# A change to a kernel

A Trainium2 kernel in raw Bass. Each change is traced through the code before it is run; then its result is given, and at the end why.

## The inputs

From the reference program:

~~~python
D_MODEL = 1024
BATCH = 1
SEQ = 256
DEPTH = 2
GRID_W = 64
CTX_LEN = 256
HEAD_DIM = 64
RW_HEADS = 8
RW_DIM = RW_HEADS * HEAD_DIM
LORA_W = 64
LORA_A = 64
LORA_V = 32
LORA_G = 128
ATT_HEADS = 8
KV_HEADS = 2
GROUP = ATT_HEADS // KV_HEADS
ATT_DIM = ATT_HEADS * HEAD_DIM
KV_DIM = KV_HEADS * HEAD_DIM
WINDOW = 128
BLOCK_Q = 128
SPAN = BLOCK_Q + 2 * WINDOW
ATT_SCALE = HEAD_DIM ** -0.5
ROPE_THETA = 10000.0
RW_IN = 3 * RW_DIM + LORA_W + LORA_A + LORA_G
ATT_IN = ATT_DIM + 2 * KV_DIM
N_IN = RW_IN + ATT_IN + 2 * D_MODEL
RW_SPLITS = [RW_DIM, 2 * RW_DIM, 3 * RW_DIM, 3 * RW_DIM + LORA_W, 3 * RW_DIM + LORA_W + LORA_A]
D_FF = 2816
N_EXPERTS = 8
TOP_K = 2
D_FF_EXPERT = 3584
N_DENSE = (DEPTH + 1) // 2
N_MOE = DEPTH // 2
N_VRES = DEPTH - 1
RMS_EPS = 1e-6
GN_EPS = 64e-5
NEG_INF = -1e30
kernel_name = 'hybrid_rwkv7_swa_moe_dit_block'
~~~

The reference program's inputs, by name, type and shape:

~~~text
x: float32 [1, 256, 1024]
c: float32 [1, 1024]
ctx: float32 [1, 256, 1024]
c_ctx: float32 [1024]
norm1: float32 [2, 1024]
norm2: float32 [2, 1024]
w_mod: float32 [2, 1024, 6144]
b_mod: float32 [2, 6144]
w_in: float32 [2, 1024, 4608]
tshift: float32 [2, 2, 1792]
w0: float32 [2, 2, 512]
w_decay_up: float32 [2, 2, 64, 512]
a0: float32 [2, 2, 512]
w_iclr_up: float32 [2, 2, 64, 512]
v0: float32 [1, 512]
w_vres_down: float32 [1, 1024, 32]
w_vres_up: float32 [1, 32, 512]
w_gate_up: float32 [2, 128, 512]
k_k: float32 [2, 512]
k_a: float32 [2, 512]
r_k: float32 [2, 8, 64]
lnx_g: float32 [2, 512]
lnx_b: float32 [2, 512]
q_norm: float32 [2, 64]
k_norm: float32 [2, 64]
sink: float32 [2, 8]
w_br_rwkv: float32 [2, 512, 1024]
w_br_attn: float32 [2, 512, 1024]
w_out: float32 [2, 1024, 1024]
ffn_gate: float32 [1, 1024, 2816]
ffn_up: float32 [1, 1024, 2816]
ffn_down: float32 [1, 2816, 1024]
router: float32 [1, 1024, 8]
moe_gate: float32 [1, 8, 1024, 3584]
moe_up: float32 [1, 8, 1024, 3584]
moe_down: float32 [1, 8, 3584, 1024]
~~~

## The kernel

This version passes the check below. Parts that the changes do not touch are left out, as marked.

~~~python
import numpy as np
import concourse.bass as bass
from concourse import mybir
from contextlib import ExitStack
P = 128
D = 1024
KT = D // P
CTX = LAT = 256
T = CTX + LAT
HD = 64
CH = 64
NCH = CTX // CH
# ... lines 13 to 39 left out
for _name, _w in [("ident", 128), ("strict", 256), ("incl", 256), ("level", 6 * 2 * 128), ("cos", 256), ("sin", 256), ("rot", 128),
                  ("bones", 128), ("bmean", 128), ("mean", 128), ("ones", 128), ("before", 128), ("amask", 512),
# ... lines 42 to 45 left out
def constants():
# ... lines 47 to 54 left out
    put("strict", np.stack([fwd, fwd.T], 1))
    put("incl", np.stack([fwd | (s == t), fwd.T | (s == t)], 1))
    lv = []
    for k in range(6):
        n = 1 << k
        m = (s // (2 * n) == t // (2 * n)) & ((s // n) % 2 == 0) & ((t // n) % 2 == 1)
        lv.append(np.stack([m, m.T], 1))
# ... lines 62 to 68 left out
    put("cos", np.tile(np.cos(ang).T, (2, 1)))
    put("sin", np.tile(np.sin(ang).T, (2, 1)))
# ... lines 71 to 80 left out
    put("mean", np.full((P, P), 1.0 / D))
# ... lines 82 to 93 left out
class Signal:
    def __init__(self, sem, name, book):
        self.sem, self.name, self.book, self.n = sem, name, book, 0
    def done(self, ins, *key):
        ins.then_inc(self.sem, 1)
        self.n += 1
        if key:
            self.book[(self.name,) + key] = self.n
# ... lines 102 to 105 left out
def build(nc, a, out, x_mid, vf_mid, h_mid, book):
# ... lines 107 to 113 left out
    with ctx:
        def sb(name, n, dt=f32):
            return ctx.enter_context(nc.sbuf_tensor(name, [P, n], dt))
# ... lines 117 to 120 left out
        nrm = sb("nrm", 32)
        rstd = sb("rstd", 512)
        csil = sb("csil", KT * 32)
        ctrl = sb("ctrl", 16, i32)
        small = sb("small", 256)
        tidx = sb("tidx", 16, u32)
        sizes = [("hbuf", KT * T), ("work", WORK), ("proj", 14 * T), ("yatt", NB * T), ("mw", 2304)]
        H_AT, W_AT, P_AT, Y_AT = (sum(n_ for _, n_ in sizes[:i]) for i in range(4))
        with ExitStack() as layers:
            hbuf, work, proj, yatt, mw = (layers.enter_context(nc.sbuf_tensor(n_, [P, w_], f32)) for n_, w_ in sizes)
        f32r = mybir.dt.float32r
        def over(*parts):
            made, at = {}, 0
            with ExitStack() as s:
                for name, place, n_ in parts:
                    if place > at:
                        s.enter_context(nc.sbuf_tensor("below_" + name, [P, place - at], f32))
# ... lines 138 to 141 left out
        R = over(("in_w", W_AT + 4096, 4 * BLOCK), ("in_h", W_AT + 10240, 12 * T), ("in_h2", W_AT + 17408, 4 * T), ("in_w2", Y_AT, 2 * BLOCK))
        R.update(over(("mo_h_lo", H_AT, KT * T), ("mo_m_lo", W_AT + 4096, KT * T), ("mo_w2", W_AT + 10240, 2 * BLOCK),
                      ("mo_h_hi", W_AT + 12288, KT * T), ("mo_w", W_AT + 16384, 3 * BLOCK), ("mo_w3", P_AT, BLOCK),
                      *((f"mo_m_hi{i}", P_AT + (3 + 3 * i) * T, 2 * T) for i in range(NB))))
        R.update(over(("gu_h_lo", H_AT, KT * T), ("gu_w2", W_AT + 17408, BLOCK), ("gu_h_hi", P_AT, KT * T),
                      ("gu_w", P_AT + KT * T, 3 * BLOCK), ("gu_w3", Y_AT, 2 * BLOCK)))
        sb("kept", KT * T + MOE_F32)
# ... lines 149 to 151 left out
        bank = [ctx.enter_context(nc.psum_tensor(f"bank{i}", [P, 512], f32)) for i in range(8)]
        def sem(name):
            return ctx.enter_context(nc.semaphore(name))
        pe_done = Signal(sem("pe_done"), "pe", book)
        act_done = Signal(sem("act_done"), "act", book)
        dve_done = Signal(sem("dve_done"), "dve", book)
        pool_done = Signal(sem("pool_done"), "pool", book)
        ring_full = [sem(f"ring_full{i}") for i in range(NS)]
        const_loaded, par_loaded, mw_loaded, x_loaded, c_loaded = (sem(n) for n in
                                                                   ("const_loaded", "par_loaded", "mw_loaded", "x_loaded", "c_loaded"))
        x_stored, vf_stored, vf_loaded, out_stored = (sem(n) for n in ("x_stored", "vf_stored", "vf_loaded", "out_stored"))
        h_stored, h_free, h_loaded = (sem(n) for n in ("h_stored", "h_free", "h_loaded"))
        X = {n: sem("moe_" + n) for n in ("key", "key2", "gat", "xg", "gt", "gtc", "silu", "act", "tr", "trc", "trl", "yc", "xl", "hi", "lo", "wused", "sc", "add", "zero")}
        def C(name, *dims):
            v = co[:, CO[name][0]:CO[name][1]]
            return v if not dims else v.rearrange("p (a b) -> p a b", a=dims[0])
        ident = C("ident")
        strict = C("strict", 2)
        incl = C("incl", 2)
        level = C("level", 12)
        amask = C("amask", 2)
# ... lines 173 to 175 left out
        def wk(off, n, *dims):
            v = work[:, off:off + n]
            if len(dims) == 1:
                return v.rearrange("p (a b) -> p a b", a=dims[0])
            if len(dims) == 2:
                return v.rearrange("p (a b c) -> p a b c", a=dims[0], b=dims[1])
            return v
        h3 = hbuf[:, :].rearrange("p (k t) -> p k t", k=KT)
        pr = proj[:, :].rearrange("p (k t) -> p k t", k=14)
        ya = yatt[:, :].rearrange("p (k t) -> p k t", k=NB)
        x3 = wk(0, 4096, KT)
# ... lines 187 to 226 left out
        def h_parts(stage, l, k):
            c0, nt = cols(l)
            at = slice(T * k, T * k + T)
            if stage == "mg":
                return R["mo_h_hi"][:, T * k:T * k + nt], R["mo_h_lo"][:, T * k + c0:T * k + c0 + nt]
            if stage == "wo":
                return R[f"mo_m_hi{k // 2}"][:, T * (k % 2):T * (k % 2) + nt], R["mo_m_lo"][:, T * k:T * k + nt]
            if stage == "in":
                return R["in_h"][:, at], R["in_h"][:, T * (KT + k):T * (KT + k) + T] if k < 4 else R["in_h2"][:, T * (k - 4):T * (k - 4) + T]
# ... lines 236 to 258 left out
        def mod_beside(place, i):
            if place == "proj":
# ... lines 261 to 267 left out
        soft = lambda u: small[:, 8 * (u % 3):8 * (u % 3) + 8]
# ... lines 269 to 281 left out
        def hb(off, n, *dims):
            v = hbuf[:, off:off + n]
# ... lines 284 to 313 left out
        def cols(l):
            return (0, T) if l == 0 else (CTX, LAT)
# ... lines 316 to 332 left out
        def _(sp):
# ... lines 334 to 361 left out
            sp.dma_start(out, x3[:, :, CTX:T]).then_inc(out_stored, 16)
            sp.wait_ge(out_stored, 16)
        @block.tensor
        def _(pe):
            seen = {}
            def need(sig, *key):
                n = sig.count(*key)
                if seen.get(sig.name, 0) < n:
                    seen[sig.name] = n
                    pe.wait_ge(sig.sem, n)
            def mm(o_, lhsT, rhs, start=True, stop=True, **kw):
                return pe.matmul(o_, lhsT, rhs, start=start, stop=stop, **kw)
# ... lines 374 to 380 left out
            def mod_rows(l, n):
                w = next_item()[:, :].rearrange("p (k c) -> p k c", k=KT)
                cs3 = csil[:, :].rearrange("p (k c) -> p k c", k=KT)
                before = (l, n - 1 if l == 0 and n >= 8 else n - 2)
                if before[1] >= 0:
                    need(dve_done, "modt", *before)
                for k in range(KT):
                    g = k % 4
                    ins = mm(mod_bank(l, n)[32 * g:32 * g + 32, :], cs3[:, k, :], w[:, k, :], start=(k < 4), stop=(k >= 4),
                             tile_position=(0, 32 * g), skip_group_check=True)
                pe_done.done(ins, "modrow", l, n)
                item_done()
            def split_product(o_, stage, l, i):
# ... lines 394 to 400 left out
                    mm(o_, wh[:, k, :], hh, start=(k == 0), stop=False)
                    mm(o_, wl[:, k, :], hh, start=False, stop=False)
                    ins = mm(o_, wh[:, k, :], hl, start=False, stop=(k == KT - 1))
                pe_done.done(ins, "used", stage, l, i)
                if what != "mg" and i % 4 == 3:
                    taken[0] += 1
            def mod_turn(l, n):
                need(act_done, "modrow", l, n)
                for j in range(4):
                    ins = mm(mod_bank(l, n)[:, 2 * j:2 * j + 2], mod_row(n)[:, 128 * j:128 * j + 128], C("sel"))
                pe_done.done(ins, "modt", l, n)
            def mod_step(place, i):
                starts, ends = mod_beside(place, i)
                if ends:
# ... lines 415 to 433 stand in the diff
                        if bi >= 4:
                            need(act_done, "proj", l, bi - 4)
                        else:
                            need(act_done, "rms1", l)
                        split_product(bank[bi % 4][:, :], "in", l, bi)
                        pe_done.mark("proj", l, bi)
                        i = norm_at(bi)
                        if i is not None:
                            need(act_done, "qsq", l, i)
                            if i >= 1:
                                need(act_done, "qrms", l, i - 1)
                            pe_done.done(mm(bank[4][:, :], C("bmean"), wk(3072 + 512 * (i % 2), 512)), "qms", l, i)
                        i = norm_at(bi - 1)
                        if i is not None:
# ... lines 448 to 450 left out
                            pe_done.done(mm(bank[5][:, 0:256], C("rot"), att[:, i, CTX:T]), "qrot", l, i)
                        if l == 0:
                            mod_step("proj", bi)
                for tb in range(4):
                    if tb == 0:
                        need(act_done, "proj", l, 19)
                        need(dve_done, "qrot", l, 4)
                    ins = pe.transpose(bank[4][:, 128 * tb:128 * tb + 128], att[:, 5, 128 * tb:128 * tb + 128], ident)
                pe_done.done(ins, "vtok", l)
# ... lines 460 to 462 left out
                def score(u):
# ... lines 464 to 472 left out
                    pe_done.done(ins, "score", l, u)
                def turn_probs(u):
# ... lines 475 to 480 left out
                    pe_done.done(ins, "pT", l, u)
                def times_values(u):
# ... lines 483 to 490 left out
                    pe_done.done(ins, "pv", l, u)
# ... lines 492 to 500 left out
                if l == 1:
                    pe.wait_ge(mw_loaded, 32)
                    need(act_done, "yatt", 1, NB - 1)
                    for k in range(KT):
                        ins = mm(bank[7][0:32, :], mvd[:, k, :], h3[:, k, :], start=(k == 0), stop=(k == KT - 1))
                    pe_done.done(ins, "vdown")
                    need(act_done, "vdown")
                    for b in range(NB):
                        if b >= 1:
                            need(act_done, "vsig", b - 1)
                        pe_done.done(mm(bank[7][:, :], mvu[0:32, P * b:P * b + P], rstd[0:32, :]), "vup", b)
                pe.wait_ge(mw_loaded, 16 * (l + 1))
                def head(jn, i):
                    _, b, q = jn
                    q0 = 256 * q
                    if i == 1:
                        need(act_done, "kksq", *jn)
                        pe_done.done(mm(bank[6][:, 256:512], C("bones"), j_sq), "kkss", *jn)
                    if i == 2:
# ... lines 520 to 524 left out
                        pe_done.done(ins, "lora", *jn)
                    if i == 4:
                        need(dve_done, "coef", *jn)
                        need(act_done, "sig", *jn)
                        pe_done.done(mm(bank[7][:, 0:256], C("bones"), j_rs), "coef", *jn)
                def post(jn, i):
# ... lines 531 to 533 left out
                    if i == 0:
                        need(act_done, "y", *jn)
                        pe_done.done(mm(bank[7][:, 0:256], C("bmean"), j_Y), "ymean", *jn)
                    if i == 1:
                        need(act_done, "ysq", *jn)
                        pe_done.done(mm(bank[7][:, 256:512], C("bmean"), j_sqp), "yvar", *jn)
                        pe_done.done(mm(bank[6][:, 0:256], mgate[:, P * b:P * b + P], pr[:, 1, 256 * q:256 * q + 256]), "gate", *jn)
# ... lines 541 to 547 left out
                for jn, prev, nxt in layer_jobs(l):
# ... lines 549 to 558 left out
                    for w_, src in enumerate((j_K, j_B)):
                        for s in range(8):
# ... lines 561 to 564 left out
                            if s % 2:
                                pe_done.done(ins, "gram", *jn, w_, s // 2)
                    n = 0
                    for src, m_ in ((j_K, 8), (j_B, 8), (j_v, 4)):
                        for g in range(m_ // 4):
# ... lines 570 to 575 left out
                            pe_done.done(ins, "tok", *jn, n)
                            n += 1
                    for lv in range(6):
                        for d in range(2):
                            need(pool_done, "um", *jn, lv, d)
                            if lv == 0:
                                for c in range(4):
                                    ins = pe.transpose(bank[3 * d][:, 128 * c:128 * c + 128], j_Um[:, 4 * d + c, :], ident)
                                pe_done.done(ins, "x", *jn, lv, d)
# ... lines 585 to 589 left out
                            pe_done.done(ins, "x", *jn, lv, d)
                        if lv == 0:
                            continue
                        for d in range(2):
# ... lines 594 to 601 left out
                            pe_done.done(ins, "mn", *jn, lv, d)
# ... lines 603 to 609 left out
                    for c in range(NCH):
                        for d in range(2):
# ... lines 612 to 619 left out
                            pe_done.done(mm(bank[3 * d][:, 0:128], j_kap[:, s, :], j_S[:, d, :], start=False), "R", *jn, c, d)
# ... lines 621 to 627 left out
                        for d in range(2):
# ... lines 629 to 631 left out
                            pe_done.done(mm(bank[3 * d][:, 128:256], j_N[:, s, :], j_R[:, d, :]), "U", *jn, c, d)
                        for d in range(2):
# ... lines 634 to 637 left out
                            pe_done.done(mm(bank[3 * d][:, 256:384], j_Bt[:, s, :], j_Un[:, d, :], start=False), "state", *jn, c, d)
                            if emit:
                                ins = mm(bank[6][:, 128 * ch:128 * ch + 128], j_Un[:, d, :], j_Qb[:, s, :], start=False,
                                         stop=(c == NCH - 1 and d == 1), skip_group_check=True)
                                pe_done.done(ins, "y", *jn, c, d)
# ... lines 643 to 647 left out
                for n in range(KT):
# ... lines 649 to 655 left out
                    for g in range(2):
# ... lines 657 to 659 left out
                        pe_done.done(ins, "mb", l, n, g)
# ... lines 661 to 671 left out
                for k in range(KT):
# ... lines 673 to 675 left out
                    ins = mm(bank[0][:, 0:nt], C("mean"), wk(12288 + 512 * k, nt), start=(k == 0), stop=(k == KT - 1))
                pe_done.done(ins, "ms2", l)
# ... lines 678 to 680 left out
                if l == 0:
                    need(act_done, "rms2", l)
                    for n in range(11):
# ... lines 684 to 689 left out
                        mod_step("ffn", n)
                    for n in range(KT):
# ... lines 692 to 694 left out
                        if n >= 2:
                            need(dve_done, "res2", n - 2)
                        for k in range(NFF):
                            ins = mm(bank[n % 2][:, :], w[:, k, :], wk(4096 + 512 * k, 512), start=(k == 0), stop=(k == NFF - 1))
                        pe_done.done(ins, "dn", n)
                        item_done()
                        mod_step("ffn", 11 + n)
                else:
                    w = next_item()[:, 0:64].rearrange("p (k e) -> p k e", k=KT)
                    for tb in range(2):
                        for k in range(KT):
                            ins = mm(bank[1][:, 8 * tb:8 * tb + 8], h3[:, k, CTX + P * tb:CTX + P * tb + P], w[:, k, :],
                                     start=(k == 0), stop=(k == KT - 1))
                    pe_done.done(ins, "logits")
                    item_done()
                    for tb in range(2):
                        for g in range(2):
                            for k in range(4):
                                ins = pe.transpose(bank[4 + 2 * tb + g][:, 128 * k:128 * k + 128],
                                                   h3[:, 4 * g + k, CTX + P * tb:CTX + P * tb + P], ident)
                            pe_done.done(ins, "htok", tb, g)
                    need(dve_done, "mask")
                    rmask = rt[:, 0:16].rearrange("p (t e) -> p t e", t=2)
                    mm(bank[0][:, 0:8], C("before"), rmask[:, 0, :]).then_inc(X["wused"], 1)
                    mm(bank[0][:, 8:16], C("before"), rmask[:, 1, :], stop=False).then_inc(X["wused"], 1)
                    mm(bank[0][:, 8:16], C("ones"), rmask[:, 0, :], start=False).then_inc(X["wused"], 1)
                    mm(bank[0][:, 16:24], C("ones"), rmask[:, 0, :], stop=False)
                    pe_done.done(mm(bank[0][:, 16:24], C("ones"), rmask[:, 1, :], start=False), "rank")
# ... lines 723 to 751 left out
                    with pe.Fori(0, jobs_here) as j:
                        pe.wait_ge(X["xl"], j * 2 + 2)
                        def transposes(c):
# ... lines 755 to 757 left out
                            else:
                                pe.wait_ge(X["add"], j * 4 + 1)
# ... lines 760 to 766 left out
                        for kind, c in order:
                            for half in range(2):
                                u = unit(kind, c, half)
                                if kind == "d" and half == 0:
                                    pe.wait_ge(X["trl"], j * EC + (c + 1))
                                    if c == 0:
                                        pe.wait_ge(X["add"], j * 4 + 4)
# ... lines 774 to 801 left out
                            if (kind, c) == ("d", EC - 2):
                                transposes(EC - 1)
                                gather(j + 1, 1)
                    scatter(jobs_here)
        @block.scalar
        def _(act):
            seen = {}
            def need(sig, *key):
                n = sig.count(*key)
                if seen.get(sig.name, 0) < n:
                    seen[sig.name] = n
                    act.wait_ge(sig.sem, n)
            def af(o_, i_, f, *key, **kw):
                act_done.done(act.activation(o_, i_, f, **kw), *key)
# ... lines 816 to 824 stand in the diff
            cs3 = csil[:, :].rearrange("p (k c) -> p k c", k=KT)
            af(cs3[:, :, 0:2], rstd[:, 0:16].rearrange("p (k c) -> p k c", k=KT), ACT.Silu, "csil")
            def mod_rows(l, n):
                need(pe_done, "modrow", l, n)
                if n >= 2:
                    need(pe_done, "modt", l, n - 2)
                af(mod_row(n), mod_bank(l, n)[:, :], ACT.Copy, "modrow", l, n)
            def mod_step(place, i):
                starts, _ = mod_beside(place, i)
                if starts:
                    mod_rows(*starts)
            def high_part(stage, l, i):
                if i >= blocks_of[stage]:
                    return
                j, place, _ = block_item(stage, l, i)
                if place == 0:
                    act.wait_ge(ring_full[j % NS], 16 * (j // NS + 1))
                if i >= DB:
                    need(pe_done, "used", stage, l, i - DB)
# ... lines 844 to 849 stand in the diff
                        af(h3[:, k, 0:CTX], h3[:, k, 0:CTX], ACT.Identity, "hctx", stage, l, k,
                           scale=nrm[:, 16 * i + 2 * k + 1:16 * i + 2 * k + 2], bias=modv[:, 24 * i + k, 1:2])
                    if k >= 1:
                        need(act_done, "hctx", stage, l, k - 1)
                        need(dve_done, "hlat", stage, l, k - 1)
                        af(h_parts(stage, l, k - 1)[0], h3[:, k - 1, :], ACT.Copy, "hhi", stage, l, k - 1)
# ... lines 856 to 871 stand in the diff
                        need(dve_done, "qn", l, i - 1)
                    if i < 4:
                        af(rstd[:, :], bank[4][:, :], ACT.Sqrt, "qrms", l, i, scale=float(HD), bias=small[:, 243:244])
                    else:
                        af(rstd[:, :], bank[4][:, :], ACT.Sqrt, "qrms", l, i, bias=small[:, 240:241])
                for bi in range(20):
                    high_part("in", l, bi + 2)
                    need(pe_done, "proj", l, bi)
                    if 2 <= bi < 8:
                        if l == 1 and bi == 2:
                            act.wait_ge(x_stored, 16)
                        src = [4, 5, 0, 1, 2, 3][bi - 2]
                        af(att[:, src, :], bank[bi % 4][:, :], ACT.Copy, "proj", l, bi)
                    else:
# ... lines 886 to 889 left out
                        af(pad[:, :, 1:257], bank[bi % 4][:, :].rearrange("p (a b) -> p a b", a=2), ACT.Copy, "proj", l, bi)
# ... lines 891 to 896 left out
                    if i is not None:
                        if i >= 2:
                            need(pe_done, "qms", l, i - 2)
                        af(wk(3072 + 512 * (i % 2), 512), att[:, i, :], ACT.Square, "qsq", l, i)
# ... lines 901 to 903 left out
                    if l == 0:
                        mod_step("proj", bi)
# ... lines 906 to 908 left out
                for u in range(len(units) + 3):
                    if u < len(units):
# ... lines 911 to 915 left out
                        af(probs(u, nk), score_bank(u)[:, 0:128 * nk], ACT.Exp, bias=soft(u)[:, 1:2], accum_out=soft(u)[:, 2:3])
                        af(soft(u)[:, 3:4], V("sink", b + 4 * hh), ACT.Exp, "exp", l, u, bias=soft(u)[:, 1:2])
# ... lines 918 to 933 left out
                if l == 1:
                    need(pe_done, "vdown")
                    af(rstd[0:32, :], bank[7][0:32, :], ACT.Copy, "vdown")
                    for b in range(NB):
# ... lines 938 to 940 left out
                        af(wk(512 * (b % 2), 512), bank[7][:, :], ACT.Sigmoid, "vsig", b, bias=V("v0", b))
                def head(jn, i):
                    _, b, q = jn
                    if i == 0:
                        need(dve_done, "kkt", *jn)
                        af(j_sq, j_kkt, ACT.Square, "kksq", *jn)
                    if i == 1:
                        need(pe_done, "kkss", *jn)
                        af(j_rs, bank[6][:, 256:512], ACT.Sqrt, "kkrms", *jn, bias=small[:, 241:242])
                    if i == 2:
                        need(pe_done, "lora", *jn)
                        for d in range(2):
                            af(j_lw[:, d, :], bank[7][:, 256 * d:256 * d + 256], ACT.Sigmoid, bias=V("w0", 4 * d + b))
                        for d in range(2):
                            af(j_ic[:, d, :], bank[6][:, 256 * d:256 * d + 256], ACT.Sigmoid, "sig", *jn, bias=V("a0", 4 * d + b))
                    if i == 3:
                        need(dve_done, "cum", *jn)
                        af(jj_P[turn(jn)], j_L, ACT.Exp)
                        af(j_Q, j_L, ACT.Exp, "decay", *jn, scale=-1.0)
# ... lines 960 to 966 left out
                        need(dve_done, "kr", *jn)
                        for h in range(2):
                            af(jj_kap[turn(jn)][64 * h:64 * h + 64, :, 64 * h:64 * h + 64], jj_kr[turn(jn)][64 * h:64 * h + 64, :, 0, :],
                               ACT.Copy, "bd", *jn)
                def post(jn, i):
                    if not emits(jn):
                        return
                    if i == 0:
                        need(dve_done, "yc", *jn)
                        af(j_sqp, j_Y, ACT.Square, "ysq", *jn)
                    if i == 1:
                        need(pe_done, "yvar", *jn)
                        af(j_rsp, bank[7][:, 256:512], ACT.Sqrt, "yrms", *jn, bias=small[:, 242:243])
                first = layer_jobs(l)[0][0]
# ... lines 981 to 987 stand in the diff
                need(pool_done, "zeroed", l)
                for i in range(4):
                    head(first, i)
                for c in range(4):
                    spread(first, c)
                for jn, prev, nxt in layer_jobs(l):
                    b, q = jn[1:]
                    for n in range(5):
                        need(pe_done, "tok", *jn, n)
                        dst = [j_Kt[:, 0:4, :], j_Kt[:, 4:8, :], j_Bt[:, 0:4, :], j_Bt[:, 4:8, :], j_Vt[:, :, :]][n]
                        af(dst, bank[6 + n % 2][:, :].rearrange("p (a b) -> p a b", a=4), ACT.Copy, "tok", *jn, n)
                    for lv in range(1, 6):
                        for d in range(2):
# ... lines 1001 to 1021 left out
                act.dma_start(hbuf[:, :], h_mid).then_inc(h_loaded, 16)
# ... lines 1023 to 1026 left out
                for k in range(KT):
                    af(h_parts("mg", l, k)[0], h3[:, k, c0:c0 + nt], ACT.Copy, "hhi", "mg", l, k)
# ... lines 1029 to 1031 left out
                for n in range(KT):
# ... lines 1033 to 1039 left out
                    if n == 0:
                        act.dma_start(x3, a["x"] if l == 0 else x_mid).then_inc(x_loaded, 16)
# ... lines 1042 to 1044 left out
                for k in range(KT):
                    high_part("mo", l, 18 + k)
                    need(dve_done, "res1", l, k)
                    af(wk(12288 + 512 * k, nt), x3[:, k, c0:c0 + nt], ACT.Square, "sq2", l, k)
                need(pe_done, "ms2", l)
                af(rstd[:, 0:nt], bank[0][:, 0:nt], ACT.Sqrt, "rms2", l, bias=small[:, 240:241])
                if l == 1:
                    need(dve_done, "xr2", l)
                    for k in range(KT):
                        af(h3[:, k, CTX:CTX + 128], h3[:, k, CTX:CTX + 128], ACT.Identity, *(("h2", l) if k == KT - 1 else ()),
                           scale=nrm[:, 16 + 2 * k:17 + 2 * k], bias=modv[:, 24 + k, 0:1])
                if l == 0:
                    for i in range(2):
                        high_part("gu", l, i)
                    modulated("gu", l)
                    act.dma_start(pv[:, :], a["pv"][1]).then_inc(par_loaded, 16)
                    act.dma_start(mw[:, :], a["mw"][1]).then_inc(mw_loaded, 16)
                    for f in range(NFF):
                        high_part("gu", l, 2 * f + 2)
                        need(pe_done, "gu", f, 0)
                        if f >= 2:
                            need(dve_done, "hff", f - 2)
                        af(wk(15360 + 512 * (f % 2), 512), bank[2 * (f % 2)][:, :], ACT.Silu, "silu", f)
                        high_part("gu", l, 2 * f + 3)
# ... lines 1069 to 1076 stand in the diff
                            need(pe_done, "htok", tb, g)
                            af(m_htok[:, tb, 512 * g:512 * g + 512], bank[4 + 2 * tb + g][:, :], ACT.Copy, "htok", tb, g)
                    need(dve_done, "gap")
                    af(small[:, 32:34], small[:, 34:36], ACT.Exp, "gap")
                    need(dve_done, "ctrl")
                    jobs_here = act.value_load(ctrl[0:1, NJ + 1:NJ + 2], min_val=NE, max_val=NJ)
                    def gathered(j, g):
                        act.wait_ge(X["gat"], j * 2 + (g + 1))
                        act.activation(xg_hi[:, 4 * g:4 * g + 4, :], bank[6][:, :].rearrange("p (a b) -> p a b", a=4),
                                       ACT.Copy).then_inc(X["xg"], 1)
                    def outputs(j):
                        act.wait_ge(X["wused"], j * NU + WB)
                        for g in range(2):
                            act.activation(m_y[:, 512 * g:512 * g + 512], [bank[5], bank[7]][g][:, :], ACT.Copy).then_inc(X["yc"], 1)
# ... lines 1091 to 1128 left out
        def _(dve):
            seen = {}
            def need(sig, *key):
                n = sig.count(*key)
                if seen.get(sig.name, 0) < n:
                    seen[sig.name] = n
                    dve.wait_ge(sig.sem, n)
            def dv(ins, *key, hold=True):
                dve_done.done(ins, *key)
                if hold:
                    dve.wait_ge(dve_done.sem, dve_done.n)
# ... lines 1140 to 1142 left out
            dv(dve.memset(csil[:, :], 0.0), "czero")
            for i, e_ in enumerate((EPS, 1e-12, GN_EPS, HD * EPS)):
                dv(dve.memset(small[:, 240 + i:241 + i], e_), "eps")
            dve.wait_ge(const_loaded, 16)
            def mod_turned(l, n):
                need(pe_done, "modt", l, n)
                dve.wait_ge(par_loaded, 16 * (l + 1))
                bm = pv[:, PV["bmod"][0] + 4 * n:PV["bmod"][0] + 4 * n + 4].unsqueeze(2).to_broadcast([P, 4, 2])
                dv(tt(modv_of[l][:, 4 * n:4 * n + 4, :], mod_bank(l, n)[:, 0:8].rearrange("p (m v) -> p m v", v=2), bm, ALU.add), "modt", l, n)
            def mod_step(place, i):
                _, ends = mod_beside(place, i)
                if ends:
                    mod_turned(*ends)
            def norm_scale(i):
# ... lines 1157 to 1174 stand in the diff
                        need(act_done, "hhi", stage, l, k - 2)
                        hi, lo = h_parts(stage, l, k - 2)
# ... lines 1177 to 1196 stand in the diff
                    dv(dve.memset(pad[:, :, 257:258], 0.0))
                for m in range(14):
                    if l == 0 and m == 2:
                        mod_step("proj", 4)
                    need(act_done, "proj", l, m if m < 2 else m + 6)
                    pad = wk(8192 + 516 * (m % 2), 516, 2)
                    o_ = pr[:, m, :].rearrange("p (a b) -> p a b", a=2)
                    dv(ts(o_, pad[:, :, 1:257], c0m[:, m:m + 1], None, ALU.mult))
                    dv(stt(o_, pad[:, :, 0:256], V("mu0", m), o_, ALU.mult, ALU.add))
                    dv(stt(o_, pad[:, :, 2:258], V("mu1", m), o_, ALU.mult, ALU.add), "shift", l, m)
                    i = norm_at(m + 6)
                    if i is not None:
                        need(act_done, "qrms", l, i)
                        dv(dve.reciprocal(rstd[:, :], rstd[:, :]))
                        dv(stt(att[:, i, :], att[:, i, :], V("qn") if i < 4 else V("kn"), rstd[:, :], ALU.mult, ALU.mult), "qn", l, i)
                    i = norm_at(m + 5)
                    if i is not None:
                        need(pe_done, "qrot", l, i)
                        t_ = wk(9728, 256)
                        dv(tt(t_, bank[5][:, 0:256], C("sin"), ALU.mult))
                        dv(tt(att[:, i, CTX:T], att[:, i, CTX:T], C("cos"), ALU.mult))
                        dv(tt(att[:, i, CTX:T], att[:, i, CTX:T], t_, ALU.add), "qrot", l, i)
                    if l == 0 and m >= 2:
                        mod_step("proj", m + 6)
                units = attention_units(l)
                for u in range(len(units) + 1):
# ... lines 1223 to 1227 left out
                    if u >= 1:
                        v = u - 1
                        need(act_done, "exp", l, v)
                        dv(tt(soft(v)[:, 4:5], soft(v)[:, 2:3], soft(v)[:, 3:4], ALU.add))
                        dv(dve.reciprocal(soft(v)[:, 5:6], soft(v)[:, 4:5]))
# ... lines 1233 to 1237 left out
                if l == 1:
                    for b in range(NB):
# ... lines 1240 to 1245 left out
                        dv(tt(v_, v_, t_, ALU.add), "vres", b)
# ... lines 1247 to 1255 left out
                def head(jn, i):
# ... lines 1257 to 1261 left out
                    if i == 1:
                        need(act_done, "kkrms", *jn)
                        dv(dve.reciprocal(j_rs, j_rs))
                        dv(tt(j_kk, j_kkt, j_rs, ALU.mult))
                    if i == 2:
                        need(act_done, "sig", *jn)
                        dv(ts(j_lw, j_lw, DECAY, None, ALU.mult))
                        for d in range(2):
                            for c in range(4):
# ... lines 1271 to 1273 left out
                                dv(dve.tensor_tensor_scan(out=o_, data0=i_, data1=i_, initial=0.0, op0=ALU.add, op1=ALU.bypass),
                                   *(("cum",) + jn if (d, c) == (1, 3) else ()), hold=(d, c) == (1, 3))
                    if i == 3:
                        dv(ts(j_kh, j_ic, 1.0, V("ka", b), ALU.subtract, ALU.mult))
                        k2 = k_.unsqueeze(1).to_broadcast([P, 2, 256])
                        dv(stt(j_kh, j_kh, 1.0, k2, ALU.add, ALU.mult))
                        dv(tt(j_rs, j_kh[:, 0, :], j_kh[:, 1, :], ALU.add))
# ... lines 1281 to 1305 left out
                def post(jn, i):
# ... lines 1307 to 1312 left out
                    if i == 2:
                        need(act_done, "yrms", *jn)
                        dv(dve.reciprocal(j_rsp, j_rsp))
                        dv(tt(j_Y, j_Y, j_rsp, ALU.mult))
                        dv(ts(j_Y, j_Y, V("lg", b), V("lb", b), ALU.mult, ALU.add))
                        dv(tt(j_Y, j_Y, jj_cv[turn(jn)], ALU.add))
# ... lines 1319 to 1326 left out
                for jn, prev, nxt in layer_jobs(l):
# ... lines 1328 to 1344 left out
                    for lv in range(6):
                        for d in range(2):
                            N_, M_ = j_N[:, 4 * d:4 * d + 4, :], j_M[:, 4 * d:4 * d + 4, :]
                            if lv == 0:
                                need(pool_done, "um", *jn, lv, d)
                                dv(stt(N_, j_Um[:, 4 * d:4 * d + 4, :], -1.0, idb, ALU.mult, ALU.add), hold=False)
                                need(pe_done, "x", *jn, lv, d)
                                need(pe_done, "tok", *jn, 1)
                                dv(stt(M_, bank[3 * d][:, :].rearrange("p (a b) -> p a b", a=4), -1.0, idb, ALU.mult, ALU.add),
# ... lines 1354 to 1364 left out
                    for c in range(NCH):
# ... lines 1366 to 1368 left out
                        for d in range(2):
# ... lines 1370 to 1372 left out
                            dv(tt(j_S[:, d, :], j_S[:, d, :], bank[3 * d][:, 256:384], ALU.add))
# ... lines 1374 to 1384 left out
                for k in range(KT):
                    need(act_done, "hhi", "mg", l, k)
                    hi, lo = h_parts("mg", l, k)
                    dv(tt(lo, h3[:, k, c0:c0 + nt], hi.bitcast(f32), ALU.subtract), "hlo", "mg", l, k, hold=False)
# ... lines 1389 to 1392 left out
                for n in range(KT):
# ... lines 1394 to 1402 left out
                    dv(tt(m_, m_, s1, ALU.add), "merge", l, n)
# ... lines 1404 to 1406 left out
                dve.wait_ge(x_loaded, 16 * (l + 2))
                spans = [(0, CTX, 1), (CTX, LAT, 0)] if l == 0 else [(CTX, LAT, 0)]
                for n in range(KT):
                    low_part("mo", l, 18 + n)
                    need(pe_done, "wo", l, n)
                    for s0_, n_, v in spans:
                        dv(stt(x3[:, n, s0_:s0_ + n_], bank[n % 2][:, s0_ - c0:s0_ - c0 + n_], modv[:, 16 + n, v:v + 1],
                               x3[:, n, s0_:s0_ + n_], ALU.mult, ALU.add), "res1", l, n, hold=False)
                need(act_done, "rms2", l)
                dv(dve.reciprocal(rstd[:, 0:nt], rstd[:, 0:nt]))
                if l == 1:
                    dv(tt(h3[:, :, c0:c0 + nt], x3[:, :, c0:c0 + nt], rstd[:, 0:nt].unsqueeze(1).to_broadcast([P, KT, nt]), ALU.mult), "xr2", l)
                    for k in range(KT):
                        dv(ts(h3[:, k, CTX + 128:T], h3[:, k, CTX + 128:T], nrm[:, 16 + 2 * k:17 + 2 * k], modv[:, 24 + k, 0:1], ALU.mult, ALU.add),
                           *(("h2", l) if k == KT - 1 else ()), hold=False)
                if l == 0:
                    for i in range(2):
                        low_part("gu", l, i)
                    modulated("gu", l)
                    for f in range(NFF):
# ... lines 1427 to 1431 left out
                        if f % 2:
                            mod_step("ffn", f // 2)
                    for n in range(KT):
                        need(pe_done, "dn", n)
                        for s0_, n_, v in spans:
                            dv(stt(x3[:, n, s0_:s0_ + n_], bank[n % 2][:, s0_:s0_ + n_], modv[:, 40 + n, v:v + 1],
                                   x3[:, n, s0_:s0_ + n_], ALU.mult, ALU.add), "res2", n)
                        mod_step("ffn", 11 + n)
                    dve_done.book[("dve", "ffn", 0)] = dve_done.n
                    continue
                need(pe_done, "logits")
                lg = small[:, 96:112].rearrange("p (t e) -> p t e", t=2)
                top = small[:, 112:128].rearrange("p (t e) -> p t e", t=2)
# ... lines 1445 to 1449 left out
                tf = small[:, 128:144].rearrange("p (t e) -> p t e", t=2)
                dv(dve.tensor_copy(tf, ti))
                dv(tt(small[:, 34:36].unsqueeze(2), top[:, :, 1:2], top[:, :, 0:1], ALU.subtract), "gap")
# ... lines 1453 to 1455 left out
                iota = C("iota")
# ... lines 1457 to 1459 left out
                dv(tt(mask, one1, w8, ALU.add), "mask")
                need(act_done, "gap")
                dv(ts(small[:, 36:38], small[:, 32:34], 1.0, None, ALU.add))
                dv(dve.reciprocal(small[:, 38:40], small[:, 36:38]))
                dv(tt(small[:, 40:42], small[:, 32:34], small[:, 38:40], ALU.mult))
                for tb in range(2):
                    dv(ts(w8[:, tb, :], w8[:, tb, :], small[:, 40 + tb:41 + tb], None, ALU.mult))
                    dv(stt(w8[:, tb, :], one1[:, tb, :], small[:, 38 + tb:39 + tb], w8[:, tb, :], ALU.mult, ALU.add))
# ... lines 1468 to 1474 left out
                dv(tt(keys[:, :, 0:8], keys[:, :, 0:8], one1, ALU.add))
# ... lines 1476 to 1479 left out
                dv(dve.tensor_tensor_scan(out=place, data0=over, data1=over, initial=0.0, op0=ALU.add, op1=ALU.bypass))
                for i in range(3):
# ... lines 1482 to 1485 left out
                    dv(dve.tensor_reduce(rt[:, 144 + i:145 + i], rt[:, 136:144], AX.X, ALU.add))
                    for tb in range(2):
                        dv(stt(rt[:, 136:144], keys[:, tb, 0:8], -128.0, sel, ALU.add, ALU.mult))
                        dv(dve.tensor_reduce(keys[:, tb, 8 + i:9 + i], rt[:, 136:144], AX.X, ALU.add))
                        dv(tt(rt[:, 136:144], w8[:, tb, :], sel, ALU.mult))
                        dv(dve.tensor_reduce(wts[:, tb, 8 + i:9 + i], rt[:, 136:144], AX.X, ALU.add))
# ... lines 1492 to 1494 left out
                dv(ts(rt[0:1, 150:151], place[0:1, 7:8], float(NE), None, ALU.add))
# ... lines 1496 to 1509 left out
                def scattered(j, units_done):
                    for g in range(4):
# ... lines 1512 to 1514 left out
                        for k in range(2):
                            kk_ = 2 * g + k
                            ins = dve.scalar_tensor_tensor(x3[:, kk_, CTX:T], bank[4 + g][:, 256 * k:256 * k + 256], modv[:, 40 + kk_, 0:1],
                                                           x3[:, kk_, CTX:T], ALU.mult, ALU.add)
                        ins.then_inc(X["add"], 1)
# ... lines 1520 to 1554 left out
                dve.wait_ge(X["add"], jobs_here * 4 + 4)
                dv(dve.tensor_copy(small[:, 200:201], small[:, 34:35]), "final")
        @block.gpsimd
        def _(pool):
            seen = {}
            def need(sig, *key):
                n = sig.count(*key)
                if seen.get(sig.name, 0) < n:
                    seen[sig.name] = n
                    pool.wait_ge(sig.sem, n)
            for l in range(L):
                for i in range(20):
                    need(act_done, "whi", "in", l, i)
                    hi, lo = block_parts("in", i)
                    pool_done.done(pool.tensor_tensor(lo, raw_block("in", l, i), hi.bitcast(f32), ALU.subtract), "wlo", "in", l, i)
# ... lines 1570 to 1580 left out
                for v_ in (wk(*J["kapbd"]), hb(1024, 1024), wk(*J["Kbd"]), wk(*J["Bbd"]), wk(*J["vbd"])):
                    pool_done.done(pool.memset(v_, 0.0), "zeroed", l)
                pool.wait_ge(pool_done.sem, pool_done.n)
                def spread(jn):
                    need(dve_done, "bb", *jn)
                    need(act_done, "decay", *jn)
                    for h in range(2):
                        hs = slice(64 * h, 64 * h + 64)
                        s8 = lambda ap: ap.rearrange("p d (c t) -> p (d c) t", c=4)
                        pool_done.done(pool.tensor_tensor(j_B[hs, :, hs], s8(j_bb[hs, :, :]), s8(j_Q[hs, :, :]), ALU.mult), "bd", *jn)
                spread(layer_jobs(l)[0][0])
                for jn, prev, nxt in layer_jobs(l):
                    for lv in range(6):
                        for d in range(2):
# ... lines 1595 to 1600 left out
                            pool_done.done(pool.tensor_tensor(j_Um[:, 4 * d:4 * d + 4, :], j_U[:, 4 * d:4 * d + 4, :],
# ... lines 1602 to 1608 left out
def kernel(**inputs):
# ... lines 1610 to 1615 left out
    for _ in range(2):
# ... lines 1617 to 1620 left out
        x_mid = nc.dram_tensor("x_mid", (P, KT, T), f32, kind="Internal").ap()
        vf_mid = nc.dram_tensor("vf_mid", (P, NB, T), f32, kind="Internal").ap()
        h_mid = nc.dram_tensor("h_mid", (P, KT * T), f32, kind="Internal").ap()
        build(nc, aps, out, x_mid, vf_mid, h_mid, book)
# ... lines 1625 to 1627 left out
def lay_out(i):
# ... lines 1629 to 1638 left out
    o["x"] = c32(x.T.reshape(KT, P, T).transpose(1, 0, 2))
# ... lines 1640 to 1653 left out
    for l in range(L):
# ... lines 1655 to 1666 left out
        put("norm1", i["norm1"][l].reshape(KT, P).T)
        put("norm2", i["norm2"][l].reshape(KT, P).T)
        put("bmod", i["b_mod"][l].reshape(48, P).T)
        for q in range(2):
            put(f"mu{q}", np.stack([i["tshift"][l, q][cs] for cs in rwcols], 1))
        put("w0", i["w0"][l].reshape(8, P).T)
        put("a0", i["a0"][l].reshape(8, P).T)
        for n, s in (("kk", "k_k"), ("ka", "k_a"), ("lg", "lnx_g"), ("lb", "lnx_b")):
            put(n, i[s][l].reshape(NB, P).T)
        put("rk", i["r_k"][l].reshape(NB, P).T)
        if l:
            put("v0", i["v0"][l - 1].reshape(NB, P).T)
# ... lines 1679 to 1710 left out
~~~

## The check

Each version is built for the chip and then run in the instruction-level simulator with its race detector on. The run must end, and the outputs must be finite and agree with the reference within bounds. A version can fail by a data race, a semaphore race, a deadlock, NaN or inf, wrong values, a read of memory that it has not written, or a refusal by the build. The simulator fills memory that was never written with NaN and refuses most reads of bytes that still belong to an earlier tile.

## Change 1, to the kernel above

~~~diff
--- before.py
+++ after.py
@@ -415,19 +415,25 @@
                     mod_turn(*ends)
                 if starts:
                     mod_rows(*starts)
-            pe.wait_ge(const_loaded, 16)
+            def first_norm(l):
+                for k in range(KT):
+                    need(act_done, "sq1", l, k)
+                    ins = mm(bank[2][:, :], C("mean"), proj[:, T * k:T * k + T], start=(k == 0), stop=(k == KT - 1))
+                pe_done.done(ins, "ms1", l)
             for l in range(L):
                 if l == 0:
                     need(act_done, "csil")
-                    for n in range(5):
+                    mod_rows(0, 0)
+                    mod_rows(0, 1)
+                    pe.wait_ge(const_loaded, 16)
+                    mod_turn(0, 0)
+                    first_norm(0)
+                    for n in range(2, 5):
                         if n < 4:
                             mod_rows(0, n)
-                        if n >= 1:
-                            mod_turn(0, n - 1)
-                for k in range(KT):
-                    need(act_done, "sq1", l, k)
-                    ins = mm(bank[0][:, :], C("mean"), wk(4096 + 512 * k, 512), start=(k == 0), stop=(k == KT - 1))
-                pe_done.done(ins, "ms1", l)
+                        mod_turn(0, n - 1)
+                else:
+                    first_norm(1)
                 for n in range(5):
                     for j in range(4):
                         bi = 4 * n + j
@@ -816,9 +822,9 @@
             def own():
                 act.wait_ge(act_done.sem, act_done.n)
             act.dma_start(rstd[:, 0:16], a["c"]).then_inc(c_loaded, 16)
+            act.dma_start(x3, a["x"]).then_inc(x_loaded, 16)
             act.dma_start(co[:, :], a["consts"]).then_inc(const_loaded, 16)
             act.dma_start(pv[:, :], a["pv"][0]).then_inc(par_loaded, 16)
-            act.dma_start(x3, a["x"]).then_inc(x_loaded, 16)
             act.dma_start(mw[:, :], a["mw"][0]).then_inc(mw_loaded, 16)
             need(dve_done, "eps")
             act.wait_ge(c_loaded, 16)
@@ -844,6 +850,7 @@
                 af(block_parts(stage, i)[0], raw_block(stage, l, i), ACT.Copy, "whi", stage, l, i)
             def modulated(stage, l):
                 i = 0 if stage == "in" else 1
+                need(dve_done, "scale", l, i)
                 for k in range(KT + 1):
                     if k < KT:
                         need(dve_done, "xr", stage, l, k)
@@ -856,16 +863,24 @@
             for l in range(L):
                 modv = modv_of[l]
                 if l == 0:
-                    for n in range(4):
-                        mod_rows(0, n)
+                    mod_rows(0, 0)
+                    mod_rows(0, 1)
                     act.wait_ge(x_loaded, 16)
                 for k in range(KT):
-                    af(wk(4096 + 512 * k, 512), x3[:, k, :], ACT.Square, "sq1", l, k)
+                    if l:
+                        need(dve_done, "res2", k)
+                    af(proj[:, T * k:T * k + T], x3[:, k, :], ACT.Square, "sq1", l, k)
+                if l:
+                    act.dma_start(x_mid, x3).then_inc(x_stored, 16)
                 need(pe_done, "ms1", l)
-                af(rstd[:, :], bank[0][:, :], ACT.Sqrt, "rms1", l, bias=small[:, 240:241])
+                af(rstd[:, :], bank[2][:, :], ACT.Sqrt, "rms1", l, bias=small[:, 240:241])
+                if l == 0:
+                    mod_rows(0, 2)
+                    mod_rows(0, 3)
                 for i in range(2):
                     high_part("in", l, i)
                 modulated("in", l)
+                act.dma_start(h_mid, hbuf[:, :]).then_inc(h_stored, 16)
                 def q_rms(i):
                     need(pe_done, "qms", l, i)
                     if i >= 1:
@@ -981,7 +996,6 @@
                 need(pe_done, "proj", l, 19)
                 if l == 1:
                     need(pe_done, "vdown")
-                act.dma_start(h_mid, hbuf[:, :]).then_inc(h_stored, 16)
                 act.wait_ge(h_stored, 16 * (l + 1))
                 act.sem_inc(h_free, 1)
                 need(dve_done, "ready", l)
@@ -1069,8 +1083,6 @@
                         if f % 2:
                             mod_step("ffn", f // 2)
                     mod_step("ffn", 11)
-                    need(dve_done, "ffn", 0)
-                    act.dma_start(x_mid, x3).then_inc(x_stored, 16)
                 else:
                     for tb in range(2):
                         for g in range(2):
@@ -1157,18 +1169,21 @@
                 g_ = pv[:, PV[("norm1", "norm2")[i]][0]:][:, 0:KT].unsqueeze(2).to_broadcast([P, KT, 2])
                 n3 = nrm[:, 16 * i:16 * i + 16].rearrange("p (k v) -> p k v", v=2)
                 dv(tt(n3, modv[:, 24 * i + 8:24 * i + 16, :], g_, ALU.mult))
-                dv(tt(n3, n3, g_, ALU.add))
+                dv(tt(n3, n3, g_, ALU.add), "scale", l, i)
             def low_part(stage, l, i):
                 if i >= blocks_of[stage]:
                     return
                 need(act_done, "whi", stage, l, i)
                 hi, lo = block_parts(stage, i)
                 dv(tt(lo, raw_block(stage, l, i), hi.bitcast(f32), ALU.subtract), "wlo", stage, l, i, hold=False)
+            def normed(stage, l, k):
+                dv(tt(h3[:, k, :], x3[:, k, :], rstd[:, :], ALU.mult), "xr", stage, l, k)
             def modulated(stage, l):
                 i = 0 if stage == "in" else 1
                 for k in range(KT + 2):
                     if k < KT:
-                        dv(tt(h3[:, k, :], x3[:, k, :], rstd[:, :], ALU.mult), "xr", stage, l, k)
+                        if (stage, l) != ("in", 0):
+                            normed(stage, l, k)
                         dv(ts(h3[:, k, CTX:T], h3[:, k, CTX:T], nrm[:, 16 * i + 2 * k:16 * i + 2 * k + 1], modv[:, 24 * i + k, 0:1],
                               ALU.mult, ALU.add), "hlat", stage, l, k, hold=False)
                     if k >= 2:
@@ -1177,20 +1192,21 @@
                         dv(tt(lo, h3[:, k - 2, :], hi.bitcast(f32), ALU.subtract), "hlo", stage, l, k - 2, hold=False)
             for l in range(L):
                 modv = modv_of[l]
+                need(act_done, "rms1", l)
+                dv(dve.reciprocal(rstd[:, :], rstd[:, :]))
                 if l == 0:
+                    dve.wait_ge(x_loaded, 16)
+                    for k in range(KT):
+                        normed("in", 0, k)
                     for n in range(4):
                         mod_turned(0, n)
                 norm_scale(0)
+                modulated("in", l)
                 c0m = small[:, 64:78]
                 mu0 = pv[:, PV["mu0"][0]:PV["mu0"][1]]
                 mu1 = pv[:, PV["mu1"][0]:PV["mu1"][1]]
                 dv(tt(c0m, mu0, mu1, ALU.add))
                 dv(ts(c0m, c0m, -1.0, 1.0, ALU.mult, ALU.add))
-                need(act_done, "rms1", l)
-                dv(dve.reciprocal(rstd[:, :], rstd[:, :]))
-                if l == 0:
-                    dve.wait_ge(x_loaded, 16)
-                modulated("in", l)
                 for i in range(2):
                     pad = wk(8192 + 516 * i, 516, 2)
                     dv(dve.memset(pad[:, :, 0:1], 0.0), hold=False)
~~~

### Trace

1. Hunks in order.
 - PE start: the layer 0 `const_loaded` wait moves behind two `mod_rows`. `first_norm` sums into `bank[2]` from `proj[:, T*k:T*k+T]`, where `bank[0]` and `wk(4096…)` were used. In layer 0 it runs between `mod_turn(0, 0)` and `mod_rows(0, 2)`.
 - ACT start: the x load goes ahead of the constants on its queue.
 - ACT `modulated`: a new wait on `"scale", l, i`.
 - ACT layer head: `mod_rows` split 2+2; squares go to `proj`; a per-k wait on `res2` in layer 1; the `x_mid` store moves here; Sqrt reads `bank[2]`; the `h_mid` store is issued after `modulated`.
 - ACT later: the old `h_mid` issue is removed (its waits stay), and so is the `ffn` wait with the old `x_mid` store.
 - DVE: `"scale"` key; `normed` helper; for ("in", 0) all eight norms run before `mod_turned`; `rms1` wait and reciprocal go first; `c0m` goes after `modulated`.

2. Does the new layer 0 order close a cycle?
 - PE: rows0, rows1, const wait, turn0, norm sums, rows2, turn1, rows3, turn2, turn3.
 - ACT: rows0, rows1, x wait, squares 0..7, `rms1`, rows2, rows3, `modulated`.
 - DVE: `rms1`, reciprocal, eight norms, turned0..3, scale.
 - `mod_rows(0, 2)` on PE runs `need(dve_done, "modt", 0, 0)`. DVE reaches that after `rms1`, which needs PE's `ms1` over the squares, and PE emits `modt 0` before `first_norm`.
 - ACT rows2 needs PE `modrow 2` and `modt 0`; neither waits for later ACT work. PE rows3 needs DVE `modt 1`, from PE turn1, which needs ACT row 1, already emitted. Turn3 needs ACT row 3, issued before ACT waits on `"scale"`.
 - The chain has no backward edge, and the relative order of rows and turns on PE is the old one.

3. Is a constant read before its load? `mod_rows` takes `csil` and a ring item only. `C("sel")` first appears in `mod_turn(0, 0)` and `C("mean")` in `first_norm`, both after `pe.wait_ge(const_loaded, 16)`. The wait is no longer at function level, but later PE code follows it in the same stream.

4. `proj` as the square buffer. The last slice is 512·7..4096, inside 14·512 = 7168 columns, f32, written by ACT and read by PE, both legal.
 - Layer 0: first user of these bytes. The next printed writer is DVE's shift, after `act "proj"`, which follows PE `proj`, which follows `rms1`, hence `ms1`. No overlap in time.
 - Layer 1: `("gu_h_hi", P_AT, KT * T)` covers exactly these 4096 columns. Can ACT write square 0 while PE still reads them for gate/up? ACT first does `need(dve_done, "res2", 0)`; DVE emits that after `need(pe_done, "dn", 0)`; that matmul is behind every gu product on PE. The Trainium skill's PSUM page states that matmuls start and complete in program order. Closed.
 - The former place, `wk(4096 + 512 * k)`, holds the hidden activations that dn still reads; squaring early there would have clashed, and `proj` avoids it.

5. `bank[2]`.
 - Layer 1: could ms1 meet a reader? DVE's `res2` reads `bank[n % 2]`, banks 0 and 1, and may still be at n = 6 or 7 while ms1 starts after square 0. Bank 2 differs from both. Its earlier ACT reader is `silu` at odd f; square 0 is later on ACT's strict FIFO and its semaphore follows.
 - After it, proj block 2 writes bank 2 with `need(act_done, "rms1", l)`, so ACT's read is over. Blocks 0 and 1 reuse banks 0 and 1: `rms1` follows square 7, which follows `res2 7`, so DVE is finished there too.
 - Layer 0: might `mod_bank(0, 0)` or `(0, 1)` be bank 2, with ACT or DVE still reading? The definition is left out. The `proj` phase fills banks 0..3 in rotation and 4, 5 for norms while mod steps run beside it, which points to 6 and 7. In the ffn, gate uses banks 0 and 2 by the silu line, with mod steps beside them. Nothing printed puts a mod bank on 2; this remains unseen rather than proved.

6. `mod_row(n)` is also unprinted. It must survive beside both phases. During the ffn, `proj` 0..4096 holds `gu_h_hi`, so it cannot be in the columns the squares use without breaking ffn mod steps.

7. The `"scale"` wait. In layer 0 `xr` now comes before modulation, so it no longer implies that `nrm` and `modv` are ready. ACT's `hctx` reads `nrm[:, 2k+1]` and `modv[:, k, 1]`. DVE tags the second `norm_scale` op, after turned0..3 (modv columns 0..15), so one wait covers both. `l` in `norm_scale` is the loop variable of the DVE function at call time. For ("gu", 0) the key needs `norm_scale(1)` earlier in DVE's stream; that call is left out, but `nrm[:, 16:32]` is read by gu modulation after it.

8. DVE read after write. `normed` uses `dv` with hold, so each h3 slice has landed before `hlat`. The reciprocal is held too. `hlo` waits on ACT `hhi`, which waits on `hctx` and `hlat` of that k. For l = 1 the interleave is as before. In l = 1 `normed` writes hbuf, where `gu_h_lo` lay; `rms1` follows every dn, so PE is done.

9. Early `h_mid` store. At k = KT ACT waits for `hctx 7` and `hlat 7` and has waited for all smaller ones, so h3 is final when the DMA is issued; `hlo` only reads it. Who overwrites hbuf before the store ends? The store used to be issued after PE block 19 (and `vdown` in layer 1) and still had to capture h, so no hbuf writer lies in that stretch. `act.wait_ge(h_stored, 16 * (l + 1))` still stands ahead of `sem_inc(h_free, 1)`. For layer 1's rewrite of h_mid, layer 0's load must have landed: ACT reads h3 for `"mg"` after it, the wait itself being among lines left out.

10. `x_mid` store. Issued after `need(dve_done, "res2", 7)`; the key is booked at the last span, and DVE holds every op, so all of x3 is final. x3 bytes are next overwritten by `att` at bi = 2, behind `act.wait_ge(x_stored, 16)`. The qsq squares at wk(3072…) come after that. The reload from x_mid is later on ACT. The removed `ffn` wait guarded only this store and the old squares.

11. `rstd` and `c0m`. In layer 0 `rms1` overwrites `c` bytes after `csil` completed, since PE's rows needed `csil` before ms1. `c0m` is read only by DVE's shift, after both held ops. The load swap changes no count: x's first wait is still 16 on its own semaphore.

12. The riskiest new access is ACT's square into `proj` over `gu_h_hi` in layer 1, closed by `need(dve_done, "res2", k)`. No fault was met in the printed lines; the unprinted `mod_bank` is the remaining doubt. The version should pass.

Verdict before the run: it passes the check (chance of passing: 87 in 100).

### Result

The version passed the check.

## Why change 1 passed

A near version failed with a data race:

~~~text
RaceCondition: Single-core race (core 0)
WRITE(nrm) without proper synchronization with prior op READ(nrm) which is Activation instruction #22, but this WRITE is only synchronized with Activation instructions through #19.
Prior Instruction I-10843 : ACT Activation wait:S[dve_done]>=7 out=[dt.float32@hbuf_set:[[4096, 128], [1, 256]]] in=[dt.float32@hbuf_set:[[4096, 128], [1, 256]], dt.float32@modt_set+1:[[192, 128], [1, 1]], dt.float32@nrm_set+1:[[32, 128], [1, 1]], 0] func=ActivationFunctionType.Identity  update:S[act_done]++1
[cut]
~~~

From that version to this one:

~~~diff
--- before.py
+++ after.py
@@ -851,4 +851,5 @@
             def modulated(stage, l):
                 i = 0 if stage == "in" else 1
+                need(dve_done, "scale", l, i)
                 for k in range(KT + 1):
                     if k < KT:
@@ -1169,5 +1170,5 @@
                 n3 = nrm[:, 16 * i:16 * i + 16].rearrange("p (k v) -> p k v", v=2)
                 dv(tt(n3, modv[:, 24 * i + 8:24 * i + 16, :], g_, ALU.mult))
-                dv(tt(n3, n3, g_, ALU.add))
+                dv(tt(n3, n3, g_, ALU.add), "scale", l, i)
             def low_part(stage, l, i):
                 if i >= blocks_of[stage]:
~~~

The weakest place is ACT's first `"hctx"` in layer 0. It reads `nrm` and `modv`, yet its older wait is only `need(dve_done, "xr", stage, l, k)`. Before the change DVE ran `norm_scale(0)` ahead of every `xr`, so that wait covered `nrm` as well. Now `normed("in", 0, k)` runs first.

Counting DVE's printed increments: czero 1, eps 2 to 5, reciprocal 6, first `normed` 7. The near version's message shows exactly `dve_done` >= 7 on an Identity reading `nrm_set+1` and `modt_set+1`, which is `hctx` for k = 0. The eight norms end at 14, the four `mod_turned` at 18, and `norm_scale` increments to 19 and 20. ACT was therefore free to read `nrm` before or during DVE's write.

The other direction was also open. Of ACT's printed instructions, row 3, two `high_part` copies and `hctx` 0 follow in turn, so #19 is likely the row 3 copy, which DVE reaches through `modt`, and #22 is the read.

`need(dve_done, "scale", l, i)` with the key on the second `norm_scale` operation raises the wait to 20. The rule, from the message: a write must be synchronized with the other engine's read.

The trace in hindsight. Step 7 decided it: `xr` "no longer implies that `nrm` and `modv` are ready", and one `"scale"` wait covers both; the near version's run confirms this. Step 12 named the square into `proj` as riskiest instead, a place no run shows failing.

Steps 5 and 6 rested on the unprinted `mod_bank` and `mod_row`. Step 7 left open the `norm_scale(1)` call, step 9 the wait on the `h_mid` load, and step 10 relied on the unprinted placement of `att`. The pass settles these for the simulator's check; it settles nothing about the chip.

To carry over. When a producer's loop is moved ahead of another write on the same engine, check whether a consumer's wait on that loop also stood in for the write, and count the semaphore value it now waits for.
